# A change to a kernel

A Trainium2 kernel in Tile for eight cores. Each change is traced through the code before it is run; then its result is given, and at the end why.

## The inputs

From the reference program:

~~~python
D_MODEL = 2048
BATCH = 1
SEQ = 256
DEPTH = 1
HEAD_DIM = 128
A_HEADS = 8
DIL_PATTERNS = ((128, 1), (512, 4), (2048, 16))
B_Q_HEADS = 8
B_KV_HEADS = 2
GRID_W = 64
ROPE_THETA = 10000.0
Q_BLOCK = 128
NORM_EPS = 1e-6
PEER_HEADS = 8
PEER_N_KEYS = 128
PEER_N_EXPERTS = PEER_N_KEYS * PEER_N_KEYS
PEER_QUERY_DIM = 256
PEER_TOPK = 16
TOKEN_BLOCK = 128
A_WIDTH = A_HEADS * HEAD_DIM
B_Q_WIDTH = B_Q_HEADS * HEAD_DIM
B_KV_WIDTH = B_KV_HEADS * HEAD_DIM
MIX_WIDTH = A_WIDTH + B_Q_WIDTH
IN_COLS = 3 * A_WIDTH + B_Q_WIDTH + 2 * B_KV_WIDTH
kernel_name = "hybrid_dilated_gqa_peer_encoder"
_drawn_inputs = setup_float32
def setup_float32(seed: int = 0) -> dict:
    key = jax.random.key(0)
    ks = jax.random.split(key, 12)
    f32 = jnp.float32
    x = jax.random.normal(ks[0], (BATCH, SEQ, D_MODEL), f32)
    norm1_g = 1.0 + 0.02 * jax.random.normal(ks[1], (DEPTH, D_MODEL), f32)
    w_in = jax.random.normal(ks[2], (DEPTH, D_MODEL, IN_COLS), f32) * D_MODEL ** -0.5
    q_norm_g = 1.0 + 0.02 * jax.random.normal(ks[3], (DEPTH, HEAD_DIM), f32)
    k_norm_g = 1.0 + 0.02 * jax.random.normal(ks[4], (DEPTH, HEAD_DIM), f32)
    w_out = jax.random.normal(ks[5], (DEPTH, MIX_WIDTH, D_MODEL), f32) * MIX_WIDTH ** -0.5
    norm2_g = 1.0 + 0.02 * jax.random.normal(ks[6], (DEPTH, D_MODEL), f32)
    peer_w_query = jax.random.normal(ks[7], (DEPTH, D_MODEL, PEER_HEADS * PEER_QUERY_DIM), f32) * D_MODEL ** -0.5
    peer_sub_keys = jax.random.normal(ks[8], (DEPTH, PEER_HEADS, 2, PEER_N_KEYS, PEER_QUERY_DIM // 2), f32) * (PEER_QUERY_DIM // 2) ** -0.5
    peer_u = jax.random.normal(ks[9], (DEPTH, PEER_N_EXPERTS, D_MODEL), f32) * D_MODEL ** -0.5
    peer_v = jax.random.normal(ks[10], (DEPTH, PEER_N_EXPERTS, D_MODEL), f32) * PEER_HEADS ** -0.5
    final_norm_g = 1.0 + 0.02 * jax.random.normal(ks[11], (D_MODEL,), f32)
    return {"x": x, "norm1_g": norm1_g, "w_in": w_in, "q_norm_g": q_norm_g,
            "k_norm_g": k_norm_g, "w_out": w_out, "norm2_g": norm2_g,
            "peer_w_query": peer_w_query, "peer_sub_keys": peer_sub_keys,
            "peer_u": peer_u, "peer_v": peer_v, "final_norm_g": final_norm_g}
def setup_float32(seed=0):
    import zlib
    import numpy as np
    out = dict(_drawn_inputs(seed))
    spreads = {}
    factors = {'norm1_g': 3.409,
     'q_norm_g': 7.441,
     'k_norm_g': 8.0,
     'final_norm_g': 8.462,
     'norm2_g': 7.006}
    for name, (base, spread) in spreads.items():
        noise = np.random.default_rng([zlib.crc32(name.encode()), seed]).standard_normal(out[name].shape)
        drawn = base * np.exp(spread * noise) if base else spread * noise
        out[name] = __import__('jax').numpy.asarray(drawn.astype(out[name].dtype))
    for name, factor in factors.items():
        out[name] = (out[name] * factor).astype(out[name].dtype)
    return out
def setup_inputs():
    return {k: jnp.asarray(v).astype(jnp.bfloat16) for k, v in setup_float32(0).items()}
~~~

## The kernel

This version passes the check below.

~~~python
import math
import ml_dtypes
import numpy as np
import concourse.bass as bass
from concourse import mybir
BF = mybir.dt.bfloat16
F32 = mybir.dt.float32
I32 = mybir.dt.int32
U32 = mybir.dt.uint32
A = mybir.AluOpType
AF = mybir.ActivationFunctionType
AX = mybir.AxisListType
G = [list(range(8))]
KB = 1024
EPS = 1e-6
SC = 128 ** -0.5
def input_shard_spec():
    return {
        "peer_u": (None, ("core_a", "core_b", "hbm"), None),
        "peer_v": (None, ("core_a", "core_b", "hbm"), None),
    }
def _consts():
    i = np.arange(128)
    ident = np.eye(128)
    iota = np.tile(i[None, :], (128, 1))
    mask = (i[:, None] % 32 == i[None, :] % 32).astype(np.float32)
    sel = [(i[None, :] == 2 * i[:, None] + j - 128 * h).astype(np.float32) for h in range(2) for j in range(2)]
    cb = np.concatenate([ident, iota, mask] + sel, axis=1).astype(ml_dtypes.bfloat16)
    t = np.arange(256, dtype=np.float32)
    inv = (10000.0 ** (-np.arange(0, 64, 2, dtype=np.float32) / 64)).astype(np.float32)
    ang = np.concatenate([np.floor(t / 64)[:, None] * inv, (t % 64)[:, None] * inv], axis=-1).astype(np.float32)
    c2 = np.repeat(np.cos(ang), 2, axis=1)
    s = np.sin(ang)
    s2 = np.stack([-s, s], axis=-1).reshape(256, 128)
    rope = np.stack([c2, s2], axis=1).reshape(2, 128, 2, 128).transpose(1, 2, 0, 3)
    rope = np.ascontiguousarray(rope.reshape(128, 512), dtype=np.float32)
    d = np.abs(np.arange(256)[:, None] - np.arange(256)[None, :])
    m = (d <= 64).astype(np.float64) + ((d % 4 == 0) & (d <= 256)) + ((d % 16 == 0) & (d <= 1024))
    lm = np.where(m > 0, np.log(np.maximum(m, 1)), -1e30)
    bias = np.stack([lm - 2.0 ** -(h + 1.0) * d for h in range(8)])
    bias = bias.reshape(8, 2, 128, 256).transpose(0, 2, 1, 3).reshape(8, 128, 512).astype(np.float32)
    codes = []
    for p0_, p1_, nq in SEG:
        for p in range(p0_, p1_):
            codes += [p * 16 + q for q in range(nq)]
    codes = np.tile(np.array(codes, dtype=np.int32)[None, :], (128, 1))
    return cb, rope, np.ascontiguousarray(bias), np.ascontiguousarray(codes)
SEG = ((0, 1, 16), (1, 2, 8), (2, 4, 5), (4, 8, 3), (8, 16, 1))
MAN = {mybir.EngineType.PE, mybir.EngineType.DVE, mybir.EngineType.Activation}
NC = sum((b - a) * n for a, b, n in SEG)
def exchange(tc, out, in_, stream=None, **kw):
    with tc.collective(replica_groups=G, shared_outs=[out], sems=1, stream=stream) as cc:
        (r,) = cc.sems
        n = cc.remote_dma_broadcast_einops(out, in_, remote_sem=r, **kw)
        cc.wait_inc(r, n, acquire=[out])
def kernel(tc, ins, outs):
    nc = tc.nc
    out = outs[0]
    pid = nc.partition_id()
    cb_np, rope_np, bias_np, codes_np = _consts()
    cb_d = nc.inline_tensor(cb_np, name="c_cb")
    rope_d = nc.inline_tensor(rope_np, name="c_rope")
    bias_d = nc.inline_tensor(bias_np, name="c_bias")
    codes_d = nc.inline_tensor(codes_np, name="c_codes")
    with tc.sbuf_pool(name="big", bufs=1) as big, tc.sbuf_pool(name="sm", bufs=1) as sm, tc.psum_pool(name="ps", bufs=8) as pp:
        def ps(shape=(128, 512), dt=F32):
            return pp.tile(list(shape), dt, name="ps", tag="ps")
        def at(kb, shape, dt, name):
            return big.tile(list(shape), dt, name=name, offset=int(kb * KB))
        def st(shape, dt, name):
            return sm.tile(list(shape), dt, name=name)
        UT = [at(4 * i, [128, 8, 128, 2], BF, f"ut{i}") for i in range(16)]
        xt = [at(128 + 4 * t, [128, 2048], BF, f"x{t}") for t in range(2)]
        xhi = at(136, [128, 16, 256], BF, "xhi")
        xlo = at(144, [128, 16, 256], BF, "xlo")
        wkv = at(62, [128, 16, 64], BF, "wkv")
        wqb = at(58, [128, 16, 128], BF, "wqb")
        wka = at(54, [128, 16, 128], BF, "wka")
        wqa = at(50, [128, 16, 128], BF, "wqa")
        wva = at(46, [128, 16, 128], BF, "wva")
        rope = at(44, [128, 2, 2, 128], F32, "rope")
        gq = at(37, [128, 128], BF, "gq")
        gk = at(37.25, [128, 128], BF, "gk")
        tq = at(40, [128, 2, 2, 128], F32, "tq")
        tk = at(38, [128, 2, 2, 128], F32, "tk")
        kvs = at(37.5, [128, 2, 64], F32, "kvs")
        kvr = at(33, [128, 8, 2, 64], F32, "kvr")
        qkB = at(30, [128, 2, 2, 128], F32, "qkB")
        xs = at(29, [128, 2, 256], BF, "xs")
        bias = at(26, [128, 2, 256], F32, "bias")
        skn = at(25, [128, 2, 128], BF, "skn")
        gst = at(160, [128, 8, 16, 32], BF, "gst")
        wo = at(152, [128, 2, 8, 256], BF, "wo")
        wq = at(160, [128, 8, 2, 256], BF, "wq")
        x1t = at(168, [128, 8, 2, 256], BF, "x1t")
        cb = st([128, 7, 128], BF, "cb")
        g1n = st([16, 128], BF, "g1n")
        g2c = st([128, 2], BF, "g2c")
        def dep(x, y, sync=True):
            c = mybir.DependencyClass.Sync if sync else mybir.DependencyClass.NoSync
            tc.add_manual_dep(x.ins, y.ins.name, mybir.DependencyInfo(c, mybir.DependencyReason.DATA), reason="order")
        cbv = cb_d[:].rearrange("p (a b) -> p a b", a=7)
        nc.scalar.dma_start(out=cb[:, 0:1], in_=cbv[:, 0:1])
        nc.scalar.dma_start(out=g1n[:], in_=ins["norm1_g"][0].rearrange("(k p) -> k p", p=128))
        wi = ins["w_in"][0].rearrange("(k p) c -> p k c", p=128)
        kvc = 4096 + (pid // 4) * 128 + ((pid % 4) // 2) * 256 + (pid % 2) * 64
        for h in range(2):
            for t in range(2):
                nc.sync.dma_start(out=xt[t][:, 1024 * h:1024 * h + 1024], in_=ins["x"][0, 128 * t:128 * t + 128, 1024 * h:1024 * h + 1024])
            for k in range(2 * h, 2 * h + 2):
                nc.sync.dma_start(out=wkv[:, 4 * k:4 * k + 4], in_=wi[:, 4 * k:4 * k + 4, bass.ds(kvc, 64)])
        def load_w(w, c0):
            for h in range(4):
                nc.sync.dma_start(out=w[:, 4 * h:4 * h + 4], in_=wi[:, 4 * h:4 * h + 4, bass.ds(pid * 128 + c0, 128)])
        load_w(wqb, 3072)
        load_w(wka, 1024)
        load_w(wqa, 0)
        nc.scalar.dma_start(out=gq[:], in_=ins["q_norm_g"][0].partition_broadcast(128))
        nc.scalar.dma_start(out=gk[:], in_=ins["k_norm_g"][0].partition_broadcast(128))
        nc.scalar.dma_start(out=g2c[:], in_=ins["norm2_g"][0, bass.ds(pid * 256, 256)].rearrange("(m j) -> m j", j=2))
        nc.sync.dma_start(out=rope[:], in_=rope_d[:].rearrange("p (a b c) -> p a b c", a=2, b=2))
        load_w(wva, 2048)
        nc.sync.dma_start(out=bias[:], in_=bias_d[bass.ds(pid, 1)].rearrange("a p (b c) -> (a p) b c", b=2))
        for t in range(2):
            nc.sync.dma_start(out=xs[:, t], in_=ins["x"][0, 128 * t:128 * t + 128, bass.ds(pid * 256, 256)])
        wov = ins["w_out"][0].rearrange("(a R p) c -> p a R c", a=2, R=8)
        for a in (1, 0):
            for h in range(2):
                nc.sync.dma_start(out=wo[:, a, 4 * h:4 * h + 4], in_=wov[:, a, 4 * h:4 * h + 4, bass.ds(pid * 256, 256)])
        nc.sync.dma_start(out=skn[:], in_=ins["peer_sub_keys"][0, bass.ds(pid, 1)].rearrange("a c n d -> n (a c) d"))
        wqv = ins["peer_w_query"][0].rearrange("(R q i j) c -> R q i j c", R=8, q=8, i=16)
        for q in range(8):
            nc.sync.dma_start(out=wq[:, q], in_=wqv[:, q, :, :, bass.ds(pid * 256, 256)])
        nc.sync.dma_start(out=cb[:, 1:7], in_=cbv[:, 1:7])
        def load_u(i, gate=None):
            u = at(64 + 4 * i, [128, 4, 512], BF, f"u{i}")
            ul = ins["peer_u"][0, 128 * i:128 * i + 128].rearrange("(c el) (a f) -> el a c f", el=32, a=4)
            for a in range(4):
                d = nc.sync.dma_start(out=u[32 * a:32 * a + 32], in_=ul[:, a])
                if gate is not None:
                    dep(d, gate)
            return u
        def trans_u(i, u):
            uu = u[:].rearrange("p c f -> p (c f)").bitcast(U32).rearrange("p (c b q i) -> p q c b i", c=4, b=2, q=8)
            nc.vector.transpose(out=UT[i][:].rearrange("p q e j -> p (q e j)").bitcast(U32).rearrange("p (q c e) -> p q c e", q=8, c=4), in_=uu)
        us = [load_u(i) for i in range(3)]
        idb = cb[:, 0]
        idf = st([128, 128], F32, "idf")
        nc.vector.tensor_copy(out=idf[:], in_=idb)
        ones = st([128, 128], F32, "ones")
        nc.vector.memset(ones[:], 1.0)
        onb = st([128, 1], BF, "onb")
        nc.vector.memset(onb[:], 1.0)
        nhalf = st([128, 4], F32, "nhalf")
        nc.vector.memset(nhalf[:], -0.5)
        def rstd_of(ss, n, name, w=2):
            m = st([128, w], F32, name + "m")
            nc.gpsimd.tensor_scalar(out=m[:], in0=ss, scalar1=1.0 / n, scalar2=EPS, op0=A.mult, op1=A.add)
            r = st([128, w], F32, name)
            nc.gpsimd.tensor_tensor(out=r[:], in0=m[:], in1=nhalf[:, 0:w], op=A.pow)
            return r
        def rowcast(col, name):
            dg = at(24, [128, 2, 128], F32, name + "d") if name == "r1b" else st([128, 2, 128], F32, name + "d")
            p = ps()
            for t in range(2):
                nc.vector.tensor_scalar(out=dg[:, t], in0=idf[:], scalar1=col[:, t:t + 1], scalar2=None, op0=A.mult)
                nc.tensor.matmul(p[:, 128 * t:128 * t + 128], lhsT=ones[:], rhs=dg[:, t], start=True, stop=True)
            r = at(42, [128, 256], F32, name) if name == "r1b" else st([128, 256], F32, name)
            nc.scalar.copy(out=r[:], in_=p[:, 0:256])
            return r
        ss1 = st([128, 2], F32, "ss1")
        sqj = at(20, [128, 2048], BF, "sqj")
        g1 = st([128, 16], F32, "g1")
        dm = st([128, 4], F32, "dm")
        pkv = [ps(), ps()]
        pqb = [ps(), ps()]
        def pt_hi(p, w, n, k):
            for t in range(2):
                nc.tensor.matmul(p[t][:, 0:n], lhsT=xhi[:, k, 128 * t:128 * t + 128], rhs=w[:, k], start=k == 0, stop=False)
        def pt_lo(p, w, n, k):
            for t in range(2):
                nc.tensor.matmul(p[t][:, 0:n], lhsT=xlo[:, k, 128 * t:128 * t + 128], rhs=w[:, k], start=False, stop=k == 15)
        with tc.manual_schedule(engines=MAN):
            nc.scalar.activation(out=dm[:], in_=nhalf[:], func=AF.Exp)
            g1p = ps((128, 16), BF)
            nc.tensor.transpose(g1p[:], g1n[:], idb[0:16, 0:16])
            nc.vector.tensor_copy(out=g1[:], in_=g1p[:])
            for kk in range(8):
                p = ps((128, 2, 2, 128), BF)
                for k in range(2):
                    for t in range(2):
                        c = (2 * kk + k) * 128
                        nc.tensor.transpose(p[:, k, t], xt[t][:, c:c + 128], idb)
                for k in range(2):
                    kc = 2 * kk + k
                    nc.scalar.activation(out=xhi[:, kc], in_=p[:, k].rearrange("p t n -> p (t n)"), func=AF.Copy, scale=g1[:, kc:kc + 1])
                for k in range(2):
                    kc = 2 * kk + k
                    nc.vector.scalar_tensor_tensor(out=xlo[:, kc], in0=p[:, k].rearrange("p t n -> p (t n)"), scalar=g1[:, kc:kc + 1], in1=xhi[:, kc], op0=A.mult, op1=A.subtract)
                if kk >= 3:
                    for k in (2 * kk - 6, 2 * kk - 5):
                        pt_hi(pkv, wkv, 64, k)
            for k in range(10, 16):
                pt_hi(pkv, wkv, 64, k)
            for k in range(16):
                pt_hi(pqb, wqb, 128, k)
            for k in range(16):
                pt_lo(pkv, wkv, 64, k)
            for t in range(2):
                nc.scalar.activation(out=sqj[:], in_=xt[t][:], func=AF.Square, accum_out=ss1[:, t:t + 1])
            for t in range(2):
                nc.vector.tensor_copy(out=kvs[:, t], in_=pkv[t][:, 0:64])
            for k in range(16):
                pt_lo(pqb, wqb, 128, k)
        r1 = rstd_of(ss1[:], 2048, "r1")
        exchange(tc, kvr[:], kvs[:], stream="kv", repeat="R p a f -> S p R a f")
        for tab, g in ((tq, gq), (tk, gk)):
            nc.gpsimd.tensor_tensor(out=tab[:, 0], in0=rope[:, 0], in1=g[:].unsqueeze(1).to_broadcast([128, 2, 128]), op=A.mult)
            for e in range(2):
                nc.gpsimd.tensor_tensor(out=tab[:, 1, :, e::2], in0=rope[:, 1, :, e::2], in1=g[:, 1 - e::2].unsqueeze(1).to_broadcast([128, 2, 64]), op=A.mult)
        def hd_pass(p, w, x, first, last):
            for k in range(16):
                nc.tensor.matmul(p[:, 0:256], lhsT=w[:, k], rhs=x[:, k], start=first and k == 0, stop=last and k == 15)
        sqs = st([128, 128], BF, "sqs")
        qkT = [None, None]
        def rope_norm(i, tab):
            ropd = at(18 + i, [128, 2, 128], F32, f"ropd{i}")
            rop2 = at(16 + i, [128, 2, 128], F32, f"rop2{i}")
            ssq = st([128, 2], F32, f"ssq{i}")
            for t in range(2):
                nc.scalar.activation(out=sqs[:], in_=qkB[:, i, t], func=AF.Square, accum_out=ssq[:, t:t + 1])
            rn = rstd_of(ssq[:], 128, f"rn{i}")
            for e in range(2):
                nc.vector.tensor_tensor(out=rop2[:, :, e::2], in0=qkB[:, i, :, 1 - e::2], in1=tab[:, 1, :, e::2], op=A.mult)
            nc.vector.tensor_tensor(out=ropd[:], in0=qkB[:, i], in1=tab[:, 0], op=A.mult)
            nc.vector.tensor_tensor(out=ropd[:], in0=ropd[:], in1=rop2[:], op=A.add)
            for t in range(2):
                nc.vector.tensor_scalar(out=ropd[:, t], in0=ropd[:, t], scalar1=rn[:, t:t + 1], scalar2=SC if i == 0 else None, op0=A.mult, **({"op1": A.mult} if i == 0 else {}))
            return ropd
        def rope_tr(i, ropd):
            p = ps()
            for t in range(2):
                nc.tensor.transpose(p[:, 128 * t:128 * t + 128], ropd[:, t], idf[:])
            qt = at(22 + i, [128, 256], F32, f"bT{i}")
            nc.scalar.copy(out=qt[:], in_=p[:, 0:256])
            qkT[i] = qt
        mixr = []
        def bias_mm(s):
            for t in range(2):
                nc.tensor.matmul(s[:, 256 * t:256 * t + 256], lhsT=idf[:], rhs=bias[:, t], start=t == 0, stop=False, skip_group_check=True)
        def scores(s, qT, kT, first):
            for t in range(2):
                nc.tensor.matmul(s[:, 256 * t:256 * t + 256], lhsT=qT[:, 128 * t:128 * t + 128], rhs=kT[:], start=first, stop=True, skip_group_check=True)
        def softmax_a(a, s):
            name = "AB"[a]
            mx = st([128, 2], F32, "mx" + name)
            pe = at(47, [128, 2, 256], BF, "peA") if a == 0 else at(20, [128, 2, 256], BF, "peB")
            sm_ = st([128, 2], F32, "sm" + name)
            for t in range(2):
                sv = s[:, 256 * t:256 * t + 256]
                nc.vector.tensor_reduce(out=mx[:, t:t + 1], in_=sv, axis=AX.X, op=A.max, negate=True)
                nc.scalar.activation(out=pe[:, t], in_=sv, func=AF.Exp, bias=mx[:, t:t + 1], scale=1.0, accum_out=sm_[:, t:t + 1])
            return pe, sm_
        def softmax_b(a, pe, sm_):
            rc = st([128, 2], F32, "rc" + "AB"[a])
            for t in range(2):
                nc.vector.reciprocal(out=rc[:, t:t + 1], in_=sm_[:, t:t + 1])
                nc.vector.tensor_scalar(out=pe[:, t], in0=pe[:, t], scalar1=rc[:, t:t + 1], scalar2=None, op0=A.mult)
        def tr_p(a, pe):
            p = ps((128, 2, 256), BF)
            for t in range(2):
                for kt in range(2):
                    nc.tensor.transpose(p[:, kt, 128 * t:128 * t + 128], pe[:, t, 128 * kt:128 * kt + 128], idb)
            pT = at(48, [128, 2, 256], BF, "pTA") if a == 0 else at(21, [128, 2, 256], BF, "pTB")
            nc.vector.tensor_copy(out=pT[:], in_=p[:])
            return pT
        def attend(a, pT, v):
            name = "AB"[a]
            o = ps()
            for kt in range(2):
                nc.tensor.matmul(o[:, 0:256], lhsT=v[:, kt], rhs=pT[:, kt], start=kt == 0, stop=kt == 1)
            mo = st([128, 256], BF, "mo" + name)
            g = nc.scalar.copy(out=mo[:], in_=o[:, 0:256])
            mr = at(136 + 4 * a, [128, 8, 256], BF, "mr" + name)
            exchange(tc, mr[:], mo[:], stream="m" + name, repeat="R p t -> S p R t")
            mixr.append((a, mr))
            return g
        b4 = (pid // 4) * 4
        vb = st([128, 2, 128], BF, "vb")
        kaT = at(28, [128, 256], F32, "kaT")
        qaT = at(32, [128, 256], F32, "qaT")
        va = st([128, 2, 128], BF, "va")
        with tc.manual_schedule(engines=MAN):
            for t in range(2):
                nc.vector.tensor_scalar(out=qkB[:, 0, t], in0=pqb[t][:, 0:128], scalar1=r1[:, t:t + 1], scalar2=None, op0=A.mult)
            r1b = rowcast(r1, "r1b")
            rdq = rope_norm(0, tq)
            pka = ps()
            hd_pass(pka, wka, xhi, True, False)
            hd_pass(pka, wka, xlo, False, True)
            rope_tr(0, rdq)
            nc.vector.scalar_tensor_tensor(out=kaT[:], in0=pka[:, 0:256], scalar=SC, in1=r1b[:], op0=A.mult, op1=A.mult)
            pqa = ps()
            hd_pass(pqa, wqa, xhi, True, False)
            for t in range(2):
                nc.vector.tensor_scalar(out=qkB[:, 1, t].rearrange("p (s f) -> p s f", s=2), in0=kvr[:, bass.ds(b4, 2), t], scalar1=r1[:, t:t + 1], scalar2=None, op0=A.mult)
            rdk = rope_norm(1, tk)
            for t in range(2):
                nc.gpsimd.tensor_scalar(out=vb[:, t].rearrange("p (s f) -> p s f", s=2), in0=kvr[:, bass.ds(b4 + 2, 2), t], scalar1=r1[:, t:t + 1], scalar2=None, op0=A.mult)
            hd_pass(pqa, wqa, xlo, False, True)
            sA = ps()
            bias_mm(sA)
            rope_tr(1, rdk)
            nc.vector.tensor_tensor(out=qaT[:], in0=pqa[:, 0:256], in1=r1b[:], op=A.mult)
            pva = [ps(), ps()]
            for k in range(16):
                nc.tensor.matmul(pva[0][:, 0:128], lhsT=xhi[:, k, 0:128], rhs=wva[:, k], start=k == 0, stop=k == 15)
            scores(sA, qaT, kaT, False)
            sB = ps()
            scores(sB, qkT[0], qkT[1], True)
            nc.scalar.activation(out=va[:, 0], in_=pva[0][:, 0:128], func=AF.Copy, scale=r1[:, 0:1])
            eA = softmax_a(0, sA)
            for k in range(16):
                nc.tensor.matmul(pva[1][:, 0:128], lhsT=xhi[:, k, 128:256], rhs=wva[:, k], start=k == 0, stop=k == 15)
            softmax_b(0, *eA)
            eB = softmax_a(1, sB)
            nc.scalar.activation(out=va[:, 1], in_=pva[1][:, 0:128], func=AF.Copy, scale=r1[:, 1:2])
            pTA = tr_p(0, eA[0])
            gate1 = attend(0, pTA, va)
            softmax_b(1, *eB)
            pTB = tr_p(1, eB[0])
            attend(1, pTB, vb)
        us += [load_u(i, gate1) for i in range(3, 5)]
        g2f = st([128, 2], F32, "g2f")
        nc.gpsimd.tensor_copy(out=g2f[:], in_=g2c[:])
        iotai = st([128, 128], I32, "iotai")
        nc.gpsimd.iota(iotai[:], pattern=[[1, 128]], base=0, channel_multiplier=0)
        msk = st([128, 3], I32, "msk")
        for c, v in enumerate((-128, -256, 127)):
            nc.gpsimd.iota(msk[:, c:c + 1], pattern=[[0, 1]], base=v, channel_multiplier=0)
        m15 = st([128, 2], I32, "m15")
        for c, v in enumerate((240, 15)):
            nc.gpsimd.iota(m15[:, c:c + 1], pattern=[[0, 1]], base=v, channel_multiplier=0)
        io16 = st([128, 2, 16], F32, "io16")
        for c, v in enumerate((16, 1)):
            nc.gpsimd.iota(io16[:, c], pattern=[[v, 16]], base=0, channel_multiplier=0, allow_small_or_imprecise_dtypes=True)
        codes = st([128, NC], I32, "codes")
        nc.sync.dma_start(out=codes[:], in_=codes_d[:])
        fgb = at(176, [128, 512], BF, "fgb")
        x1g = st([128, 2, 256], BF, "x1g")
        x1b = st([128, 2, 256], BF, "x1b")
        x1q = at(46, [128, 2, 256], BF, "x1q")
        hT = at(144, [128, 16, 256], BF, "hT")
        ohA = at(128, [128, 32, 128], BF, "ohA")
        ohB = at(152, [128, 32, 128], BF, "ohB")
        gr_ = at(136, [128, 8, 16, 32], BF, "grr")
        V = [None] * 16
        def trans(i):
            trans_u(i, us[i])
        x1s = at(177, [128, 8, 2, 256], BF, "x1s")
        NRAW = 4
        def mm(i, p, q0, q1):
            xx = x1t if i < NRAW else x1s
            for q in range(q0, q1):
                for j in range(2):
                    nc.tensor.matmul(p[:, 0:256], lhsT=UT[i][:, q, :, j], rhs=xx[:, q, j], start=(q == 0 and j == 0), stop=(q == 7 and j == 1))
        def evac(i, p, r2b):
            if i < NRAW:
                a = sm.tile([128, 256], F32, name="act", bufs=2)
                nc.vector.tensor_tensor(out=a[:], in0=p[:, 0:256], in1=r2b[:], op=A.mult)
                nc.scalar.activation(out=hT[:, i], in_=a[:], func=AF.Gelu_apprx_tanh)
            else:
                nc.scalar.activation(out=hT[:, i], in_=p[:, 0:256], func=AF.Gelu_apprx_tanh)
        def chunk(i, r2b):
            p = ps()
            mm(i, p, 0, 8)
            evac(i, p, r2b)
        with tc.manual_schedule(engines=MAN):
            px = [ps(), ps()]
            wos = wo[:].rearrange("p a R (m j) -> p a R j m", j=2)
            xsv = xs[:].rearrange("p t (m j) -> p t j m", j=2)
            for j in range(2):
                for t in range(2):
                    nc.tensor.matmul(px[j][:, 128 * t:128 * t + 128], lhsT=xsv[:, t, j], rhs=idb, start=t == 0, stop=False, skip_group_check=True)
            skp = ps((128, 2, 128), BF)
            skT = st([128, 2, 128], BF, "skT")
            for c in range(2):
                nc.tensor.transpose(skp[:, c], skn[:, c], idb)
            nc.scalar.copy(out=skT[:], in_=skp[:])
            for a, mr in mixr:
                for j in range(2):
                    for R in range(8):
                        nc.tensor.matmul(px[j][:, 0:256], lhsT=wos[:, a, R, j], rhs=mr[:, R], start=False, stop=(a == 1 and R == 7), skip_group_check=True)
            for i in range(3):
                trans(i)
            nc.vector.tensor_scalar(out=x1g[:, 0], in0=px[0][:, 0:256], scalar1=g2f[:, 0:1], scalar2=None, op0=A.mult)
            gate = nc.scalar.activation(out=x1g[:, 1], in_=px[1][:, 0:256], func=AF.Copy, scale=g2f[:, 1:2])
            exchange(tc, x1t[:], x1g[:], stream="x1", repeat="R (x i) j t -> S (R i) x j t", sizes=dict(i=16))
            for j in range(2):
                nc.scalar.activation(out=x1q[:, j], in_=px[j][:, 0:256], func=AF.Square)
            p = ps()
            for t in range(2):
                for j in range(2):
                    nc.tensor.matmul(p[:, t:t + 1], lhsT=x1q[:, j, 128 * t:128 * t + 128], rhs=onb[:], start=j == 0, stop=j == 1)
            ss2p = st([128, 2], F32, "ss2p")
            nc.scalar.copy(out=ss2p[:], in_=p[:, 0:2])
            ss2r = st([128, 8, 2], F32, "ss2r")
            exchange(tc, ss2r[:], ss2p[:], stream="ss", repeat="R p t -> S p R t")
            for j in range(2):
                nc.vector.tensor_copy(out=x1b[:, j], in_=px[j][:, 0:256])
            x1r = st([128, 8, 2, 32], BF, "x1r")
            exchange(tc, x1r[:], x1b[:], stream="xr", rearrange="R m j (S t) -> S m R j t")
            us += [load_u(i, gate) for i in range(5, 16)]
            for i in range(3, 5):
                trans(i)
            ss2 = st([128, 2], F32, "ss2")
            nc.vector.tensor_reduce(out=ss2[:], in_=ss2r[:].rearrange("p R t -> p t R"), axis=AX.X, op=A.add)
            r2 = rstd_of(ss2[:], 2048, "r2")
            x1c = st([128, 2, 2, 4, 32], BF, "x1c")
            for g in range(2):
                nc.gpsimd.tensor_copy(out=x1c[:, g], in_=x1r[:, g::2].rearrange("p c j t -> p j c t"))
            qTb = at(133, [128, 2, 256], BF, "qTb")
            def query(c):
                p = ps()
                for q in range(8):
                    for j in range(2):
                        nc.tensor.matmul(p[:, 0:256], lhsT=wq[:, q, j, 128 * c:128 * c + 128], rhs=x1t[:, q, j], start=(q == 0 and j == 0), stop=(q == 7 and j == 1))
                nc.scalar.copy(out=qTb[:, c], in_=p[:, 0:256])
            query(0)
            trans(5)
            r2b = rowcast(r2, "r2b")
            for q in range(6):
                nc.gpsimd.tensor_tensor(out=x1s[:, q], in0=x1t[:, q], in1=r2b[:].unsqueeze(1).to_broadcast([128, 2, 256]), op=A.mult)
            query(1)
            trans(6)
            trans(7)
            for q in range(6, 8):
                nc.vector.tensor_tensor(out=x1s[:, q], in0=x1t[:, q], in1=r2b[:].unsqueeze(1).to_broadcast([128, 2, 256]), op=A.mult)
            pc = [ps() for _ in range(4)]
            mm(0, pc[0], 0, 4)
            p = ps()
            for t in range(2):
                for c in range(2):
                    nc.tensor.matmul(p[:, 256 * t + 128 * c:256 * t + 128 * c + 128], lhsT=qTb[:, c, 128 * t:128 * t + 128], rhs=skT[:, c], start=True, stop=True)
            mm(0, pc[0], 4, 8)
            sc = at(128, [128, 2, 2, 128], F32, "sc")
            for t in range(2):
                nc.vector.tensor_scalar(out=sc[:, t].rearrange("p c n -> p (c n)"), in0=p[:, 256 * t:256 * t + 256], scalar1=r2[:, t:t + 1], scalar2=None, op0=A.mult)
            for i in range(1, 4):
                mm(i, pc[i], 0, 8)
            sci = sc[:].bitcast(I32).rearrange("p t c n -> p (t c) n")
            nc.vector.tensor_tensor(out=sci, in0=sci, in1=msk[:, 0:1].unsqueeze(2).to_broadcast([128, 4, 128]), op=A.bitwise_and)
            nc.vector.tensor_tensor(out=sci, in0=sci, in1=iotai[:].unsqueeze(1).to_broadcast([128, 4, 128]), op=A.bitwise_or)
            top = st([128, 2, 2, 16], F32, "top")
            scr = st([128, 4, 128], F32, "scr")
            tc4 = [(t, c) for t in range(2) for c in range(2)]
            for t, c in tc4:
                nc.vector.max(out=top[:, t, c, 0:8], in_=sc[:, t, c])
            evac(0, pc[0], r2b)
            for t, c in tc4:
                nc.vector.match_replace(out=scr[:, 2 * t + c], in_to_replace=top[:, t, c, 0:8], in_values=sc[:, t, c], imm_value=-3e38)
            for t, c in tc4:
                nc.vector.max(out=top[:, t, c, 8:16], in_=scr[:, 2 * t + c])
            evac(1, pc[1], r2b)
            idxi = st([128, 2, 2, 16], I32, "idxi")
            idx = st([128, 2, 2, 16], F32, "idx")
            cand = st([128, 2, NC], F32, "cand")
            o = 0
            for a0, a1, nq in SEG:
                na = a1 - a0
                nc.vector.tensor_tensor(
                    out=cand[:, :, o:o + na * nq].rearrange("p t (a b) -> p t a b", a=na),
                    in0=top[:, :, 0, a0:a1].unsqueeze(3).to_broadcast([128, 2, na, nq]),
                    in1=top[:, :, 1, 0:nq].unsqueeze(2).to_broadcast([128, 2, na, nq]), op=A.add)
                o += na * nq
            ci = cand[:].bitcast(I32)
            nc.vector.tensor_tensor(out=ci, in0=ci, in1=msk[:, 1:2].unsqueeze(2).to_broadcast([128, 2, NC]), op=A.bitwise_and)
            nc.vector.tensor_tensor(out=ci, in0=ci, in1=codes[:].unsqueeze(1).to_broadcast([128, 2, NC]), op=A.bitwise_or)
            evac(2, pc[2], r2b)
            best = st([128, 2, 16], F32, "best")
            for t in range(2):
                nc.vector.max(out=best[:, t, 0:8], in_=cand[:, t])
            nbm = st([128, 2], F32, "nbm")
            nc.vector.tensor_scalar(out=nbm[:], in0=best[:, :, 0], scalar1=-1.0, scalar2=None, op0=A.mult)
            for t in range(2):
                nc.vector.match_replace(out=scr[:, t, 0:NC], in_to_replace=best[:, t, 0:8], in_values=cand[:, t], imm_value=-3e38)
            for t in range(2):
                nc.vector.max(out=best[:, t, 8:16], in_=scr[:, t, 0:NC])
            nc.vector.tensor_tensor(out=idxi[:].rearrange("p t c n -> p (t c n)"), in0=top[:].bitcast(I32).rearrange("p t c n -> p (t c n)"), in1=msk[:, 2:3].to_broadcast([128, 64]), op=A.bitwise_and)
            nc.vector.tensor_copy(out=idx[:], in_=idxi[:])
            gz = st([128, 2], F32, "gz")
            ge = st([128, 2, 16], F32, "ge")
            nc.scalar.activation(out=gz[:, 0:1], in_=nhalf[:, 0:1], func=AF.Exp)
            for t in range(2):
                nc.scalar.activation(out=ge[:, t], in_=best[:, t], func=AF.Exp, bias=nbm[:, t:t + 1], scale=1.0, accum_out=gz[:, t:t + 1])
            for i in range(4, 6):
                chunk(i, r2b)
            pqi = st([128, 2, 2, 16], I32, "pqi")
            pqf = st([128, 2, 2, 16], F32, "pqf")
            for c in range(2):
                nc.vector.tensor_tensor(out=pqi[:, c], in0=best[:].bitcast(I32), in1=m15[:, c:c + 1].unsqueeze(2).to_broadcast([128, 2, 16]), op=A.bitwise_and)
            nc.vector.tensor_copy(out=pqf[:], in_=pqi[:])
            L = st([128, 2, 48], F32, "L")
            eq = at(130, [128, 2, 2, 16, 16], F32, "eq")
            for t, c in tc4:
                nc.vector.tensor_tensor(out=eq[:, c, t], in0=pqf[:, c, t].unsqueeze(2).to_broadcast([128, 16, 16]), in1=io16[:, c].unsqueeze(1).to_broadcast([128, 16, 16]), op=A.is_equal)
            evac(3, pc[3], r2b)
            for t, c in tc4:
                nc.vector.tensor_tensor(out=eq[:, c, t], in0=eq[:, c, t], in1=idx[:, t, c].unsqueeze(1).to_broadcast([128, 16, 16]), op=A.mult)
            gr = st([128, 2], F32, "gr")
            nc.vector.reciprocal(out=gr[:], in_=gz[:])
            for t in range(2):
                nc.vector.tensor_scalar(out=L[:, t, 32:48], in0=ge[:, t], scalar1=gr[:, t:t + 1], scalar2=None, op0=A.mult)
            for c in range(2):
                nc.vector.tensor_reduce(out=L[:, :, 16 * c:16 * c + 16], in_=eq[:, c], axis=AX.X, op=A.add)
            p6 = ps()
            mm(6, p6, 0, 4)
            p = ps()
            for t in range(2):
                nc.tensor.transpose(p[0:48, 128 * t:128 * t + 128], L[:, t], idf[:])
            LT = at(134, [48, 256], F32, "LT")
            gate2 = nc.scalar.copy(out=LT[:], in_=p[0:48, 0:256])
            mm(6, p6, 4, 8)
            evac(6, p6, r2b)
            Lr = st([128, 3, 32], F32, "Lr")
            exchange(tc, Lr[:], LT[:], stream="L", rearrange="R (a j) (S t) -> S (R j) a t", sizes=dict(a=3))
            trans(8)
            trans(9)
            chunk(7, r2b)
            for i in range(16):
                V[i] = at(64 + 4 * i, [128, 2048], BF, f"v{i}")
            def load_v(i, h, g):
                d = nc.sync.dma_start(out=V[i][:, 1024 * h:1024 * h + 1024], in_=ins["peer_v"][0, 128 * i:128 * i + 128, 1024 * h:1024 * h + 1024])
                dep(d, g)
            nLr = st([128, 32], F32, "nLr")
            nc.gpsimd.tensor_scalar(out=nLr[:], in0=Lr[:, 1], scalar1=-1.0, scalar2=None, op0=A.mult)
            for b in range(8):
                for k, t in enumerate(range(4 * b, 4 * b + 4)):
                    nc.vector.tensor_scalar(out=ohA[:, t], in0=cb[:, 1], scalar1=Lr[:, 0, t:t + 1], scalar2=Lr[:, 2, t:t + 1], op0=A.is_equal, op1=A.mult)
                    if k == 0:
                        ab = sm.tile([128, 128], BF, name="ab", bufs=2)
                        nc.scalar.activation(out=ab[:], in_=cb[:, 1], func=AF.Abs, bias=nLr[:, t:t + 1])
                        nc.scalar.activation(out=ohB[:, t], in_=ab[:], func=AF.Relu, bias=1.0, scale=-1.0)
                    else:
                        e = nc.vector if k == 2 else nc.gpsimd
                        e.tensor_scalar(out=ohB[:, t], in0=cb[:, 1], scalar1=Lr[:, 1, t:t + 1], scalar2=None, op0=A.is_equal)
                if b % 2 == 1:
                    trans(9 + b // 2 + 1)
                    chunk(8 + b // 2, r2b)
                p = ps((128, 4, 128))
                for t in range(4):
                    nc.tensor.matmul(p[:, t], lhsT=ohB[:, 4 * b + t], rhs=ohA[:, 4 * b + t], start=True, stop=True)
                gate3 = nc.scalar.copy(out=gst[:].rearrange("p s i t -> p t s i")[:, 4 * b:4 * b + 4], in_=p[:].rearrange("p t (s i) -> p t s i", s=8))
            for i in range(14, 16):
                trans(i)
            for i in range(12, 16):
                chunk(i, r2b)
            for i in range(16):
                load_v(i, 0, gate2)
            for ch in range(4):
                nc.sync.dma_start(out=fgb[32 * ch:32 * ch + 32], in_=ins["final_norm_g"][512 * ch:512 * ch + 512].partition_broadcast(32))
            for i in range(16):
                load_v(i, 1, gate3)
            exchange(tc, gr_[:], gst[:], stream="G", rearrange="R p S i t -> S p R i t")
            for i in range(16):
                hv = hT[:, i].rearrange("p (R t) -> p R t", R=8)
                nc.vector.tensor_tensor(out=hv, in0=hv, in1=gr_[:, :, i], op=A.mult)
            part = [at(0 + 2 * g, [128, 8, 4, 32], BF, f"part{g}") for g in range(4)]
            pr = [at(8 + 2 * g, [128, 8, 4, 32], BF, f"pr{g}") for g in range(4)]
            y = ps()
            def vmm(g, ch):
                d0 = 128 * (g + 4 * ch)
                p = ps()
                for i in range(16):
                    nc.tensor.matmul(p[:, 0:256], lhsT=V[i][:, d0:d0 + 128], rhs=hT[:, i], start=i == 0, stop=i == 15)
                e = nc.scalar.copy if ch % 2 else nc.vector.tensor_copy
                e(out=part[g][:, :, ch], in_=p[:, 0:256].rearrange("p (s t) -> p s t", s=8))
            def ysum(g):
                yo = y[:, 128 * g:128 * g + 128]
                for j in range(2):
                    nc.tensor.matmul(yo, lhsT=x1c[:, g // 2, j].rearrange("p c t -> p (c t)"), rhs=cb[:, 3 + 2 * (g % 2) + j], start=j == 0, stop=False)
                for R in range(8):
                    nc.tensor.matmul(yo, lhsT=pr[g][:, R].rearrange("p c t -> p (c t)"), rhs=idb, start=False, stop=R == 7)
            for g in range(4):
                for ch in range(2):
                    vmm(g, ch)
            mkf = at(22, [128, 128], F32, "mkf")
            nc.vector.tensor_copy(out=mkf[:], in_=cb[:, 2])
            for g in range(4):
                for ch in range(2, 4):
                    vmm(g, ch)
                exchange(tc, pr[g][:], part[g][:], stream=f"p{g % 2}", rearrange="R p S c t -> S p R c t")
                if g > 0:
                    ysum(g - 1)
            ysum(3)
            ysq = at(20, [128, 512], F32, "ysq")
            yss = st([128, 1], F32, "yss")
            nc.scalar.activation(out=ysq[:], in_=y[:], func=AF.Square, accum_out=yss[:])
            p = ps()
            nc.tensor.matmul(p[:, 0:1], lhsT=mkf[:], rhs=yss[:], start=True, stop=True)
            yt = st([128, 1], F32, "yt")
            nc.vector.tensor_copy(out=yt[:], in_=p[:, 0:1])
            r3 = rstd_of(yt[:], 2048, "r3", w=1)
            yo = st([128, 512], BF, "yo")
            nc.vector.scalar_tensor_tensor(out=yo[:], in0=y[:], scalar=r3[:, 0:1], in1=fgb[:], op0=A.mult, op1=A.mult)
        yr = at(24, [128, 8, 512], BF, "yr")
        exchange(tc, yr[:], yo[:], stream="y", repeat="R p f -> S p R f")
        ov = out[0].rearrange("(R t) (c f) -> c t R f", R=8, c=4)
        for ch in range(4):
            (nc.sync if ch % 2 else nc.scalar).dma_start(out=ov[ch], in_=yr[32 * ch:32 * ch + 32])
~~~

## The check

Each version is built for the chip and then run in the instruction-level simulator with its race detector on. The run must end, and the outputs must be finite and agree with the reference within bounds. A version can fail by a data race, a semaphore race, a deadlock, NaN or inf, wrong values, a read of memory that it has not written, or a refusal by the build. The simulator fills memory that was never written with NaN and refuses most reads of bytes that still belong to an earlier tile. Tile gives a tile its slot at its first write; tiles of one tag take their slots in the order in which the code first writes them, while other ready work may be reordered; a deadlock over slots is found when the kernel is built. The race detector takes semaphore waits and drains, with what follows from them, as order. Queue order serves between TensorE's matmuls and transposes, except in the row-tile case below; on another engine it does not order a compute instruction's write after an earlier compute instruction's read, whatever the distance. It also counts as data races, when nothing orders them, two engines on one PSUM bank and 32-partition quadrant, reads included; two matmuls from different row tiles of one tiling mode into one bank and quadrant; and two Pool instructions in which different Q7 cores both read or both write the same 16 partitions, the cores being counted from each operand's start partition. A wait on an engine's compute instruction covers its earlier compute instructions. Most reads of SBUF or PSUM bytes last written under another tensor's name are refused, padding included.

## Change 1, to the kernel above

~~~diff
--- before.py
+++ after.py
@@ -146,13 +146,25 @@
         us = [load_u(i) for i in range(3)]
         idb = cb[:, 0]
         idf = st([128, 128], F32, "idf")
-        nc.vector.tensor_copy(out=idf[:], in_=idb)
         ones = st([128, 128], F32, "ones")
-        nc.vector.memset(ones[:], 1.0)
         onb = st([128, 1], BF, "onb")
-        nc.vector.memset(onb[:], 1.0)
         nhalf = st([128, 4], F32, "nhalf")
-        nc.vector.memset(nhalf[:], -0.5)
+        wz = at(16, [128, 512], BF, "wz")
+        with tc.manual_schedule(engines=MAN):
+            nc.vector.memset(nhalf[:], -0.5)
+            nc.vector.memset(wz[:], 0.0)
+            nc.vector.memset(ones[:], 1.0)
+            nc.vector.memset(onb[:], 1.0)
+            nc.vector.tensor_copy(out=idf[:], in_=idb)
+        wzs = st([128, 128], BF, "wzs")
+        nc.gpsimd.memset(wzs[:], 0.0)
+        def warm(n, src=None):
+            p = ps()
+            for _ in range(n):
+                if src is None:
+                    nc.tensor.matmul(p[:], lhsT=wz[:, 0:128], rhs=wz[:], start=True, stop=True)
+                else:
+                    nc.tensor.matmul(p[:, 0:256], lhsT=wzs[:], rhs=src, start=True, stop=True)
         def rstd_of(ss, n, name, w=2):
             m = st([128, w], F32, name + "m")
             nc.gpsimd.tensor_scalar(out=m[:], in0=ss, scalar1=1.0 / n, scalar2=EPS, op0=A.mult, op1=A.add)
@@ -172,16 +184,18 @@
         sqj = at(20, [128, 2048], BF, "sqj")
         g1 = st([128, 16], F32, "g1")
         dm = st([128, 4], F32, "dm")
-        pkv = [ps(), ps()]
-        pqb = [ps(), ps()]
+        pkvb, pqbb = ps(), ps()
+        pkv = [pkvb[:, 0:64], pkvb[:, 64:128]]
+        pqb = [pqbb[:, 0:128], pqbb[:, 128:256]]
         def pt_hi(p, w, n, k):
             for t in range(2):
-                nc.tensor.matmul(p[t][:, 0:n], lhsT=xhi[:, k, 128 * t:128 * t + 128], rhs=w[:, k], start=k == 0, stop=False)
+                nc.tensor.matmul(p[t], lhsT=xhi[:, k, 128 * t:128 * t + 128], rhs=w[:, k], start=k == 0 and t == 0, stop=False, skip_group_check=True)
         def pt_lo(p, w, n, k):
             for t in range(2):
-                nc.tensor.matmul(p[t][:, 0:n], lhsT=xlo[:, k, 128 * t:128 * t + 128], rhs=w[:, k], start=False, stop=k == 15)
+                nc.tensor.matmul(p[t], lhsT=xlo[:, k, 128 * t:128 * t + 128], rhs=w[:, k], start=False, stop=k == 15, skip_group_check=True)
         with tc.manual_schedule(engines=MAN):
             nc.scalar.activation(out=dm[:], in_=nhalf[:], func=AF.Exp)
+            warm(7)
             g1p = ps((128, 16), BF)
             nc.tensor.transpose(g1p[:], g1n[:], idb[0:16, 0:16])
             nc.vector.tensor_copy(out=g1[:], in_=g1p[:])
@@ -209,7 +223,7 @@
             for t in range(2):
                 nc.scalar.activation(out=sqj[:], in_=xt[t][:], func=AF.Square, accum_out=ss1[:, t:t + 1])
             for t in range(2):
-                nc.vector.tensor_copy(out=kvs[:, t], in_=pkv[t][:, 0:64])
+                nc.vector.tensor_copy(out=kvs[:, t], in_=pkv[t])
             for k in range(16):
                 pt_lo(pqb, wqb, 128, k)
         r1 = rstd_of(ss1[:], 2048, "r1")
@@ -245,6 +259,7 @@
             nc.scalar.copy(out=qt[:], in_=p[:, 0:256])
             qkT[i] = qt
         mixr = []
+        mo_src = []
         def bias_mm(s):
             for t in range(2):
                 nc.tensor.matmul(s[:, 256 * t:256 * t + 256], lhsT=idf[:], rhs=bias[:, t], start=t == 0, stop=False, skip_group_check=True)
@@ -254,7 +269,7 @@
         def softmax_a(a, s):
             name = "AB"[a]
             mx = st([128, 2], F32, "mx" + name)
-            pe = at(47, [128, 2, 256], BF, "peA") if a == 0 else at(20, [128, 2, 256], BF, "peB")
+            pe = at(58, [128, 2, 256], BF, "peA") if a == 0 else at(20, [128, 2, 256], BF, "peB")
             sm_ = st([128, 2], F32, "sm" + name)
             for t in range(2):
                 sv = s[:, 256 * t:256 * t + 256]
@@ -271,7 +286,7 @@
             for t in range(2):
                 for kt in range(2):
                     nc.tensor.transpose(p[:, kt, 128 * t:128 * t + 128], pe[:, t, 128 * kt:128 * kt + 128], idb)
-            pT = at(48, [128, 2, 256], BF, "pTA") if a == 0 else at(21, [128, 2, 256], BF, "pTB")
+            pT = at(59, [128, 2, 256], BF, "pTA") if a == 0 else at(21, [128, 2, 256], BF, "pTB")
             nc.vector.tensor_copy(out=pT[:], in_=p[:])
             return pT
         def attend(a, pT, v):
@@ -281,6 +296,7 @@
                 nc.tensor.matmul(o[:, 0:256], lhsT=v[:, kt], rhs=pT[:, kt], start=kt == 0, stop=kt == 1)
             mo = st([128, 256], BF, "mo" + name)
             g = nc.scalar.copy(out=mo[:], in_=o[:, 0:256])
+            mo_src.append(mo[:])
             mr = at(136 + 4 * a, [128, 8, 256], BF, "mr" + name)
             exchange(tc, mr[:], mo[:], stream="m" + name, repeat="R p t -> S p R t")
             mixr.append((a, mr))
@@ -292,11 +308,11 @@
         va = st([128, 2, 128], BF, "va")
         with tc.manual_schedule(engines=MAN):
             for t in range(2):
-                nc.vector.tensor_scalar(out=qkB[:, 0, t], in0=pqb[t][:, 0:128], scalar1=r1[:, t:t + 1], scalar2=None, op0=A.mult)
-            r1b = rowcast(r1, "r1b")
+                nc.vector.tensor_scalar(out=qkB[:, 0, t], in0=pqb[t], scalar1=r1[:, t:t + 1], scalar2=None, op0=A.mult)
             rdq = rope_norm(0, tq)
             pka = ps()
             hd_pass(pka, wka, xhi, True, False)
+            r1b = rowcast(r1, "r1b")
             hd_pass(pka, wka, xlo, False, True)
             rope_tr(0, rdq)
             nc.vector.scalar_tensor_tensor(out=kaT[:], in0=pka[:, 0:256], scalar=SC, in1=r1b[:], op0=A.mult, op1=A.mult)
@@ -326,10 +342,10 @@
             eB = softmax_a(1, sB)
             nc.scalar.activation(out=va[:, 1], in_=pva[1][:, 0:128], func=AF.Copy, scale=r1[:, 1:2])
             pTA = tr_p(0, eA[0])
-            gate1 = attend(0, pTA, va)
+            attend(0, pTA, va)
             softmax_b(1, *eB)
             pTB = tr_p(1, eB[0])
-            attend(1, pTB, vb)
+            gate1 = attend(1, pTB, vb)
         us += [load_u(i, gate1) for i in range(3, 5)]
         g2f = st([128, 2], F32, "g2f")
         nc.gpsimd.tensor_copy(out=g2f[:], in_=g2c[:])
@@ -349,7 +365,7 @@
         fgb = at(176, [128, 512], BF, "fgb")
         x1g = st([128, 2, 256], BF, "x1g")
         x1b = st([128, 2, 256], BF, "x1b")
-        x1q = at(46, [128, 2, 256], BF, "x1q")
+        x1q = at(60, [128, 2, 256], BF, "x1q")
         hT = at(144, [128, 16, 256], BF, "hT")
         ohA = at(128, [128, 32, 128], BF, "ohA")
         ohB = at(152, [128, 32, 128], BF, "ohB")
@@ -387,7 +403,10 @@
             for c in range(2):
                 nc.tensor.transpose(skp[:, c], skn[:, c], idb)
             nc.scalar.copy(out=skT[:], in_=skp[:])
+            warm(4, mo_src[0])
             for a, mr in mixr:
+                if a == 1:
+                    warm(4, mo_src[0])
                 for j in range(2):
                     for R in range(8):
                         nc.tensor.matmul(px[j][:, 0:256], lhsT=wos[:, a, R, j], rhs=mr[:, R], start=False, stop=(a == 1 and R == 7), skip_group_check=True)
@@ -426,6 +445,7 @@
                     for j in range(2):
                         nc.tensor.matmul(p[:, 0:256], lhsT=wq[:, q, j, 128 * c:128 * c + 128], rhs=x1t[:, q, j], start=(q == 0 and j == 0), stop=(q == 7 and j == 1))
                 nc.scalar.copy(out=qTb[:, c], in_=p[:, 0:256])
+            warm(14, x1g[:, 0])
             query(0)
             trans(5)
             r2b = rowcast(r2, "r2b")
~~~

### Trace

1. Hunks in order.
 - Preamble: the `idf`, `ones`, `onb`, `nhalf` writes are reordered under `manual_schedule`. New are `wz` (`big`, 16 KB, 1 KB), `wzs` (`sm`, 256 B) and `warm`, which takes a `ps` slot.
 - `pkv`, `pqb`: four PSUM tiles become two, `pkvb` and `pqbb`, with column slices and a new `start` rule. `warm(7)` goes before `g1p`.
 - The `kvs` copies take the slices.
 - `mo_src` is added; `peA` moves 47→58, `pTA` 48→59, `x1q` 46→60.
 - The `qkB` scaling takes the slices, and `rowcast(r1, "r1b")` moves between the two `pka` passes.
 - `gate1` becomes the copy into `moB`.
 - `warm(4, mo_src[0])` twice, `warm(14, x1g[:, 0])` once.

2. Preamble. Does each constant have a writer before its first read? `dm` reads `nhalf`, whose memset is the first DVE instruction of the block. `idf` copies `idb`, written by the first scalar DMA of `cb[:, 0:1]`. `warm(7)` reads `wz[:, 0:128]` and `wz[:]`, both covered by `nc.vector.memset(wz[:], 0.0)`. DVE waits only on the `cb` DMA for its last instruction, after `wz` is done, so no wait can turn back on it.

3. `wz` at 16..17 KB. Who else is there? `rop20` is `at(16 + i)`, 2·128·4 = 1024 B, 16..17 for i=0, and `UT[4]` is 16..20. `sqj` starts at 20. The only reader of `wz` is the `src is None` branch, used once by `warm(7)`. `rop20` is first written by DVE in `rope_norm(0)`, so it takes the bytes after those seven matmuls release them. `rop20` is written at both `e` before `ropd` reads it. The wait is DVE on PE's early work, and PE's warm matmuls wait only for the early memset: no cycle.

4. `warm` operands. `wz` gives lhsT [128,128] and rhs [128,512]; output [128,512] F32 is 2048 B, exactly one bank. The other branch has `wzs` [128,128] bf16 and rhs `moA` [128,256] or `x1g[:, 0]` [128,256], output 256 columns. All are bf16 in SBUF, output in PSUM. `wzs` is written by the Pool memset, and SBUF is legal for Pool. The products are 0 × finite and nobody reads the tile.

5. `pkvb` bits. Trip k=0: t=0 has `start=True`, clearing the bank's bits on four quadrants and overwriting columns 0..63. t=1 has `start=False`; the Trainium skill's PSUM page says a matmul without `first_mm` overwrites where the bit is clear, so columns 64..127 are overwritten and set. At k=1, k=7 and k=15 both add, and `pt_lo` adds with `start=False` for all 16 k. No second start touches the bank. `pqbb` works the same way with columns 0..127 and 128..255. If the old `start=k == 0` had stayed for t=1, it would have cleared t=0's bits; `k == 0 and t == 0` closes that.

6. Bank sharing with the reader. Could DVE copy `pkv[0]` while the t=1, k=15 matmul still writes the same bank? Both slices belong to the one tile `pkvb`, and Tile serializes two engines on one bank of a tensor, so the first copy waits for the last earlier PE write there. After that PE writes `pqbb`, another bank. For `pqbb`, the `qkB` scaling is traced after all `pt_lo(pqb)`, so the same rule holds.

7. PSUM slots, 8 of one tag. First writes: `warm` 1, `g1p` 2, kk=0..2 take 3 to 5, kk=3 takes 6, `pkvb` 7, kk=4 takes 8, kk=5 reuses the warm slot, whose only user was PE. Later `pqbb` enters while `pkvb` lives: two held, six rotating. The old code held four. After that come `pka`, the `rowcast` tile, `rope_tr`, `pqa`, `sA`, with old tiles released by copies already queued. In the mix phase `px` (2), `skp`, two warm tiles, and the `ss2p` tile make six. At `warm(14)`, `px` may still be held by the `x1b` copies, which need nothing from PE beyond the finished sums. No slot cycle.

8. `rowcast` moved. PE: `pka` hi pass, two matmuls waiting on DVE's `r1bd`, then the lo pass. DVE reaches `r1bd` after `rope_norm(0)`, which needs ACT squares of `qkB`, Pool's `rn0`, and Pool's `tq`. None waits on `pka`. The start in the `rowcast` tile is in another bank, so the open `pka` sum keeps its bits. `r1b` is first read by the `kaT` instruction, traced later; `r1bd` at 24..25 stops at `skn` (25) and `r1b` is 42..43, above `tq` 40..42.

9. Moved tiles. `wqb` is 16·128·2 = 4096 B, 58..62; its last reads are in `pt_lo(pqb)`, traced well before. `peA` 58..59, `pTA` 59..60 and `x1q` 60..61 are disjoint from each other and from `wka` (54..58) and `wkv` (62..64). `UT[14]` is 56..60 and `UT[15]` 60..64, written by `trans(14)` and `trans(15)` near the end, after those readers. `tr_p` reads `peA` whole, written for t=0,1; `pTA` and `x1q` are likewise written whole first.

10. `gate1`. `load_u(3)` and `load_u(4)` (76..84 KB) wait on the `moB` copy. Does that copy need them? It needs `vb`, `pTB` and PE; `trans(3)` comes in a later block. `attend` returns `g` each time, so the name is bound.

11. Added PE reads of `moA` and `x1g`. Their writers are the `moA` ACT copy, and DVE for `x1g[:, 0]`, traced earlier. The exchanges also only read them, and no later line writes either. `wos`/`px` accumulation across `warm` stays in its own banks.

12. Space. `big` ends at `x1s`: 177 + 8 = 185 KB = 189440 B. `sm`, at 32 B granularity:
 - constants `cb` to `wzs`, 3424; `rstd_of` tiles 320; `r2bd`, `r2b` 2048; `ss1`, `g1`, `dm`, `sqs`, `ssq` 448: 6240.
 - softmax smalls 192, `mo` 1024, `vb`, `va` 1024, `g2f` to `codes` 960, `x1g`, `x1b` 2048, `act` 2048, `skT` 512: 14048.
 - `ss2p` to `x1c` 2176, `top` 256, `scr` 2048, `idxi`, `idx` 512, `cand` 448, `best` to `ge` 320, `pqi`, `pqf` 512, `L`, `gr` 416: 20736.
 - `Lr`, `nLr`, `ab` 1024, last ones 1088: 22848.

 Total 212288 B against about 208 KiB: about 500 B left. Tight, but it fits; any reservation by the collectives is not shown.

13. Weighing. No certain fault was found. The riskiest new access is the pair of accumulations sharing `pkvb`, closed by `start=k == 0 and t == 0`; next is the space margin, closed by the sum. The forecast is that the version should pass.

Verdict before the run: it passes the check (chance of passing: 86 in 100).

### Result

The version passed the check.

## Why change 1 passed

A near version deadlocked:

~~~text
concourse.bass_interp.DeadlockException: Deadlock detected!
Tile wz_219 (needed by I-223, InstMemset from kernel.py::155) is waiting for a slot of tag 'offset=49152 bytes=1024 bufs=1 align_bytes=32' of pool 'big' (bufs=1); live tiles on the bytes of that tag's free slots: wva_134.
If tiles on the same bytes must be live at the same time, give one of them other bytes, for example with offset= or a larger ring window.
Core 0, ins I-224, InstMemset from kernel.py::156 deadlocked waiting for instruction I-223, InstMemset from kernel.py::155 to start in instruction I-224
[cut]
~~~

From that version to this one:

~~~diff
--- before.py
+++ after.py
@@ -150,5 +150,5 @@
         onb = st([128, 1], BF, "onb")
         nhalf = st([128, 4], F32, "nhalf")
-        wz = at(48, [128, 512], BF, "wz")
+        wz = at(16, [128, 512], BF, "wz")
         with tc.manual_schedule(engines=MAN):
             nc.vector.memset(nhalf[:], -0.5)
~~~

The easiest place to break is where `wz` gets its bytes. The rule comes from the check's text and the message: Tile gives a tile its slot at its first write, so bytes that an earlier-written tile still holds are refused until its last use has finished. In the passing version `wz = at(16, ...)` covers 16 to 17 KB. The other tiles there, `rop20` and `UT[4]`, are first written later, in `rope_norm(0)` and by `trans(4)`, so nothing holds the bytes.

The near version used `at(48, ...)`, 48 to 49 KB, inside `wva` (46 to 50 KB). `load_w(wva, 2048)` stands earlier in the code, and the message names `wva_134` as the live tile at offset=49152, with I-223, the `wz` memset, waiting for it. `wva` is last read by the `pva` matmuls. Those need `xhi`, which ACT writes from the transposes, and the transposes follow `warm(7)`, which reads `wz`, in the manual PE order. I-224, the `ones` memset, waits behind I-223 in the manual DVE order. The message gives the held slot and I-224; that the cycle closes through PE is likely.

The shared bank also holds: `start=k == 0 and t == 0` clears the bits once, and the t=1 matmul overwrites where they are clear, as the Trainium skill's PSUM page states.

On a chip. No chip run of this version is shown, and a pass in the simulator leaves that open.

The trace in hindsight. The forecast was right. Step 3 decided it: it asked who else holds 16 to 17 KB and found only `rop20` and `UT[4]`. It placed the write of `rop20` after the warm matmuls and did not place that of `UT[4]`, which `trans(4)` writes in a later block. The sums recount: 3424 B of constants, 22848 B for `sm`, 212288 B in all, about 500 B left. Step 12 left open whether the collectives reserve space; the pass settles that this build fits. Step 13 named `pkvb` as the riskiest access, and the pass agrees with step 5 in the simulator only.

To carry over. When a new early scratch tile is given a fixed offset, list the tiles on those bytes whose first write comes before it in the code, weight loads included, and check whether their last uses stand behind the scratch tile's own first write or its readers, in a manual engine order or through the data that they need.
